# A change to a kernel

A Trainium2 kernel in raw Bass. Each change is traced through the code before it is run; then its result is given, and at the end why.

## The inputs

From the reference program:

~~~python
D_MODEL = 1024
BATCH = 1
SEQ = 256
DEPTH = 1
CTX_LEN = 256
GRID_W = 64
D_CONV = 1024
CONV_W = 3
N_Q_HEADS = 8
N_KV_HEADS = 2
HEAD_DIM = 128
GROUP = N_Q_HEADS // N_KV_HEADS
ROPE_THETA = 10000.0
D_FF = 2816
Q_BLOCK = 128
EPS = 1e-6
N_MOD = 9
Q_W = N_Q_HEADS * HEAD_DIM
KV_W = N_KV_HEADS * HEAD_DIM
PIECE_WIDTHS = (D_CONV, D_CONV, D_CONV, Q_W, KV_W, KV_W, 2 * D_MODEL)
D_IN = int(sum(PIECE_WIDTHS))
SPLITS = tuple(int(s) for s in np.cumsum(PIECE_WIDTHS)[:-1])
DEPTH_2 = 2
CHUNK = 64
A_HEADS = 4
A_WIDTH = D_MODEL
A_HEAD_DIM = A_WIDTH // A_HEADS
CONV_WIDTH = 4
B_HEADS = 8
B_WIDTH = D_MODEL
B_HEAD_DIM = B_WIDTH // B_HEADS
SB_BLOCK = 128
POOL_WINDOWS = (2, 4, 8, 16)
C_GROUPS = len(POOL_WINDOWS)
C_WIDTH = 2 * D_MODEL
C_GROUP_DIM = C_WIDTH // C_GROUPS
N_EVEN = (DEPTH_2 + 1) // 2
N_ODD = DEPTH_2 // 2
EVEN_SPLITS = [A_WIDTH] * 5 + [A_HEADS] * 2 + [B_WIDTH] * 4
EVEN_IN = sum(EVEN_SPLITS)
EVEN_OUT = A_WIDTH + B_WIDTH
ODD_IN = 2 * C_WIDTH
def setup_inputs(seed=0):
    out = dict(first_inputs(seed))
    for name, value in second_inputs(seed + 1).items():
        if name != "x":
            out[name + "_2"] = value
    return out
def setup_inputs(seed=0):
    import zlib
    import numpy as np
    out = dict(_drawn_inputs(seed))
    spreads = {}
    factors = {'q_norm_g': 8.0,
     'k_norm_g': 8.0,
     'post_norm_g_2': 2.909,
     'bias_i_2': 64.0,
     'head_norm_g_2': 4.2}
    for name, (base, spread) in spreads.items():
        noise = np.random.default_rng([zlib.crc32(name.encode()), seed]).standard_normal(out[name].shape)
        drawn = base * np.exp(spread * noise) if base else spread * noise
        out[name] = __import__('jax').numpy.asarray(drawn.astype(out[name].dtype))
    for name, factor in factors.items():
        out[name] = (out[name] * factor).astype(out[name].dtype)
    return out
~~~

## The kernel

This version passes the check below. Parts that the changes do not touch are left out, as marked.

~~~python
from contextlib import ExitStack
import numpy as np
import concourse.bass as bass
from concourse import mybir
F32 = mybir.dt.float32
F32R = mybir.dt.float32r
ALU = mybir.AluOpType
ACT = mybir.ActivationFunctionType
AX = mybir.AxisListType.X
D = 1024
T = 256
DFF = 2816
# ... lines 13 to 70 left out
class Queue:
    def __init__(self, sem):
        self.sem, self.n, self.ops, self.seen = sem, 0, [], {}
    def wait(self, toks):
        for s, v in toks:
            if self.seen.get(id(s), 0) < v:
                self.seen[id(s)] = v
                self.ops.append(lambda e, s=s, v=v: e.wait_ge(s, v))
    def __call__(self, fn, *toks, mark=True):
# ... lines 80 to 84 left out
        self.ops.append(lambda e, s=self.sem: fn(e).then_inc(s, 1))
# ... lines 86 to 91 left out
class Ring:
    def __init__(self, aps, free=()):
        self.aps, self.n, self.free = aps, 0, [list(free) for _ in aps]
    def take(self):
# ... lines 96 to 98 left out
        free = self.free[i]
        self.free[i] = None
        return i, self.aps[i], free
    def give(self, i, *toks):
        self.free[i] = list(toks)
class Act:
    def __init__(self, h, l):
        self.h, self.l, self.tok = h, l, [[] for _ in range(h.shape[1])]
        self.ctx = [[] for _ in range(h.shape[1])]
def build_program(nc, w, out):
    with ExitStack() as ctx:
        def sem(name):
            return ctx.enter_context(nc.semaphore(name))
        def sbuf(st, name, shape, dt=F32):
            return st.enter_context(nc.sbuf_tensor(name, shape, dt))
# ... lines 114 to 119 left out
        C = sbuf(ctx, "C", [128, NCON])
        X = sbuf(ctx, "X", [128, 8, 512])
# ... lines 122 to 128 left out
        RS = sbuf(ctx, "RS", [128, 2, 512])
        MOD = sbuf(ctx, "MOD", [128, 72, 2])
        AM = sbuf(ctx, "AM", [128, 3, 2, 8])
# ... lines 132 to 134 left out
        P = ctx.enter_context(nc.psum_tensor("P", [128, 8, 512], F32))
        def vec(name, i=0, n=1):
            return V[:, VEC[name][0] + i:VEC[name][0] + i + n]
        def con(name, a=0, b=None, rows=128):
            s, e = CON[name]
            return C[0:rows, s + a:(e if b is None else s + b)]
# ... lines 141 to 144 left out
        rs = Ring([RS[:, i, :] for i in range(2)])
        NB = P[:, 7, :]
        nb_free = [[]]
        def load(i, dst, src, q=act):
            q(lambda e: e.dma_start(dst, src).then_inc(s_in[i], 16), mark=False)
            return (s_in[i], 16)
        t_v = load(0, V[:, :], w["vecs"])
        t_c = load(1, C[:, :], w["consts"])
# ... lines 153 to 156 left out
        class Stream:
# ... lines 158 to 164 left out
            def pump(self):
                while self.loaded < len(self.specs) and (
# ... lines 167 to 169 left out
                    src, nk, raw = self.specs[i]
# ... lines 171 to 178 left out
            def prep(self):
                self.pump()
                while (self.split < self.loaded and self.split < self.used + LOOK + 1):
                    i = self.split
                    src, nk, raw = self.specs[i]
# ... lines 184 to 188 left out
                    s, _, free = self.hl.take()
# ... lines 190 to 214 left out
        st = Stream()
        prog = []
        back = []
# ... lines 218 to 233 left out
        def drain():
            while back:
                tick()
        def chunks_of(wt, r0, nk, c0, n=256, raw=False):
            out_ = []
            k = 0
            while k < nk:
                m = min(4, nk - k)
                src = wt[r0 + k * 128:r0 + (k + m) * 128, c0:c0 + n].rearrange("(t p) c -> p t c", p=128)
# ... lines 243 to 245 left out
        def gemm(wt, r0, nk, c0, xa, cols, evict, transposed=True, x0=0):
            specs = chunks_of(wt, r0, nk, c0)
            a, b = cols
            def run():
# ... lines 250 to 254 left out
                for src, m, _ in specs:
                    i, h, l, toks = st.take()
                    pe.wait(toks)
                    for j in range(ng):
                        _, ps, free = slots[j]
                        pe.wait(free)
                        for k in range(m):
# ... lines 262 to 271 left out
                            else:
                                o = ps[:, 0:256]
                                ta = a + j * 128
# ... lines 275 to 277 left out
                            for n, (s_, m_) in enumerate(trip):
                                fin = last and n == 2
# ... lines 280 to 291 left out
        def call(fn):
            prog.append(([], fn))
        def split(src, x, k, cols, toks, then, scale=None):
# ... lines 295 to 297 left out
            def low():
                if scale is None:
                    tl = dve(lambda e: e.tensor_tensor(l, src, h.bitcast(F32), ALU.subtract), th)
                else:
                    tl = dve(lambda e: e.scalar_tensor_tensor(l, src, scale, h.bitcast(F32), ALU.mult,
# ... lines 303 to 305 left out
            late.append(low)
        class Stats:
            def __init__(self, n, cols, lag=1):
                self.n, self.i, self.cols = n, 0, cols
                self.lag, self.m, self.acc = lag, 0, None
                self.o = NB[:, 0:cols]
                self.late = []
            def add(self, srcs, toks):
                s, q, free = sq.take()
                c = 0
                for src, scale in srcs:
                    d = q[:, c:c + src.shape[1]]
                    c += src.shape[1]
                    t = act(lambda e, d=d, src=src, scale=scale: e.activation(d, src, ACT.Square, scale=scale), *toks, *free)
                q = q[:, 0:self.cols]
                self.m += 1
                if self.lag == 1 and self.n == 8:
                    if self.m == 1:
                        self.acc = (s, q, t)
                        return
                    if self.m < 7:
                        s0, q0, t0 = self.acc
                        t = pool(lambda e, q=q: e.tensor_tensor(q0, q0, q, ALU.add), t0, t)
                        sq.give(s, t)
                        self.acc = (s0, q0, t)
                        return
                    if self.m == 7:
                        self.late.append(self.acc)
                        self.n = 3
                self.late.append((s, q, t))
                while len(self.late) > self.lag:
                    self.sum()
            def sum(self):
# ... lines 339 to 341 left out
                    pe.wait(nb_free[0])
                self.t = pe(lambda e, o=self.o: e.matmul(o, con("one"), q, start=f, stop=g), t, t_c)
                sq.give(s, self.t)
                self.i += 1
            def finish(self):
                while self.late:
                    self.sum()
            def rstd(self, dim, src=None, t=None):
                own = src is None
                if own:
                    src, t = self.o, self.t
# ... lines 353 to 363 stand in the diff
            tmp = tmp[:, 0:xap.shape[1]]
            t1 = dve(lambda e, tmp=tmp: e.scalar_tensor_tensor(tmp, xap, scale, r, ALU.mult, ALU.mult), rtok, *xtok, *tf)
            if shift is None:
                th = act(lambda e, tmp=tmp: e.activation(h, tmp, ACT.Copy), t1, *free)
            else:
                th = act(lambda e, tmp=tmp: e.activation(h, tmp, ACT.Identity, bias=shift), t1, *free)
            def low():
                if shift is None:
                    tl = dve(lambda e: e.tensor_tensor(l, tmp, h.bitcast(F32), ALU.subtract), th, *free)
                else:
                    tl = dve(lambda e: e.scalar_tensor_tensor(l, tmp, shift, h.bitcast(F32), ALU.add,
                                                              ALU.subtract), th, *free)
                to[k] += [th, tl]
                ts.give(s, th, tl)
            late.append(low)
        def trail(n):
            while len(late) > n:
                late.pop(0)()
        tsc = act(lambda e: e.activation(SC[:, :], vec("c", 0, 16), ACT.Silu), t_v)
        mod_tok = {}
        acc_free = [[], []]
        mod_todo = []
        def mod_src(g, k):
            src = w["w_mod"][k * 128:k * 128 + 128, g * 1024:g * 1024 + 1024]
            return [(src.rearrange("p (t c) -> p t c", c=256), 4, True)]
        def mods_first():
            for c in range(4):
                specs = []
                for g in (1, 0):
                    for r in (0, 512):
                        src = w["w_mod"][r:r + 512, g * 1024 + c * 256:g * 1024 + c * 256 + 256]
                        specs.append((src.rearrange("(t p) c -> p t c", p=128), 4, True))
                def run(c=c):
                    for g in (1, 0):
                        bi, ps, bf = bg.take()
                        pe.wait([tsc] + bf)
                        for b in range(2):
                            i, a, _, toks = st.take()
# ... lines 402 to 409 left out
                            st.done(i, t)
                        for v in range(2):
                            td = dve(lambda e, ps=ps, v=v, g=g: e.tensor_tensor(
                                MOD[:, 8 * g + 2 * c:8 * g + 2 * c + 2, v], ps[:, v:v + 3:2],
                                vec("bmod", 8 * g + 2 * c, 2), ALU.add), t, t_v)
                            tg = td
                            if g == 1:
                                td = dve(lambda e, v=v: e.scalar_tensor_tensor(
                                    AM[:, 0, v, 2 * c:2 * c + 2], MOD[:, 8 + 2 * c:10 + 2 * c, v], 1.0,
                                    vec("n1", 2 * c, 2), ALU.add, ALU.mult), td)
                        bg.give(bi, tg)
                    mod_tok[0] = mod_tok[1] = am_tok[0] = td
                    first_norm(c)
                prog.append((specs, run))
        def first_norm(c):
            if c == 0:
                stt = Stats(8, 512, 2)
                for k in range(8):
# ... lines 428 to 436 stand in the diff
                hx.tok[k], hx.ctx[k] = [], []
                for v, (a, b), to in ((0, (256, 512), hx.tok), (1, (0, 256), hx.ctx)):
                    normed(X[:, k, a:b], [*x_tok[k], am_tok[0]], r[:, a:b], rt[v], AM[:, 0, v, k:k + 1],
                           mod(0, k, v), k, (a, b), to, am_tok[0])
                    trail(2)
            flush()
            if c == 3:
                rs.give(s, *hx.tok[7], *hx.ctx[7])
        def mod_out(g, ps, vs, t):
            for v in vs:
                t = dve(lambda e, v=v: e.tensor_tensor(
                    MOD[:, 8 * g:8 * g + 8, v], ps[:, v:v + 15:2], vec("bmod", 8 * g, 8), ALU.add), t, t_v)
            mod_tok[g] = t
        def mod_part(g, k, vs):
            specs = mod_src(g, k)
            def run():
                if k == 0:
                    while mod_todo:
                        tick()
                i, a, _, toks = st.take()
                for v in vs:
                    acc = ACC[v]()
                    c = SC[:, 2 * k + v:2 * k + v + 1]
                    if k == 0:
                        t = dve(lambda e, acc=acc, c=c: e.tensor_scalar(acc, a, c, None, ALU.mult), *toks, tsc, *acc_free[v])
                    else:
                        t = dve(lambda e, acc=acc, c=c: e.scalar_tensor_tensor(acc, a, c, acc, ALU.mult, ALU.add), *toks,
                                acc_free[v])
                    acc_free[v] = t if k < 7 else [t]
                st.done(i, t)
                if k == 7:
                    mod_todo.append(g)
                    back.insert(0, mod_sum(g, vs))
            prog.append((specs, run))
        def mod_sum(g, vs):
            yield
            yield
            bi, ps, bf = bg.take()
            for v in vs:
                acc = ACC[v]()
                for j in range(8):
                    t = pe(lambda e, acc=acc, j=j, v=v: e.matmul(
                        ps[:, 2 * j + v:2 * j + v + 1], acc[:, j // 2, (j % 2) * 128:(j % 2) * 128 + 128],
                        con("one", 0, 1), start=True, stop=True), *acc_free[v], *bf)
                acc_free[v] = [t]
            mod_out(g, ps, vs, t)
            bg.give(bi, mod_tok[g])
            mod_todo.remove(g)
        mod_plan = []
        def mod_list(gs):
            for g in gs:
                for k in range(8):
                    mod_plan.append((g, k, (0, 1) if g < 5 else (0,)))
        def more(n):
            for _ in range(n):
                if mod_plan:
                    mod_part(*mod_plan.pop(0))
        def need(*gs):
            for g in gs:
                while g not in mod_tok:
                    tick()
        def mod(i, k, v):
            return MOD[:, 8 * i + k, v:v + 1]
        def scales(n, name, i):
            for v in range(2 if n < 2 else 1):
                t = dve(lambda e, v=v: e.scalar_tensor_tensor(
                    AM[:, n, v, :], MOD[:, 8 * i:8 * i + 8, v], 1.0, vec(name, 0, 8), ALU.add, ALU.mult),
                    mod_tok[i])
            am_tok[n] = t
        am_tok = {}
        gm_tok = {}
        def gates(n, i):
            for v in range(2 - n):
                t = dve(lambda e, v=v: e.tensor_scalar(
                    GM[:, n, v, :], MOD[:, 8 * i:8 * i + 8, v], 0.5, None, ALU.mult), mod_tok[i])
            gm_tok[n] = t
        hx = Act(XH, XL)
        xs = {}
        x_tok = [[t_x, t_cx] for _ in range(8)]
        pe_mark = {"hx": []}
        def norm_mod(n, i, both):
            def run():
                a = 0 if both else 256
                stt = xs.pop("st", None)
                if stt is None:
                    stt = Stats(8, 512 - a)
                    for k in range(8):
                        stt.add([(X[:, k, a:512], 1.0)], x_tok[k])
# ... lines 525 to 552 stand in the diff
        def ffn(win, wout, n, both, hid, square):
            a = 0 if both else 256
            nt = 512 - a
            kept = {}
            hid_free = [[]]
            def ev_a(base):
                def evict(j, ps, tok):
                    s, tmp, free = ts.take()
                    t = act(lambda e: e.activation(tmp[:, 0:nt], ps, ACT.Silu), tok, *free)
                    kept[base + j] = (s, tmp[:, 0:nt], t)
                    return [t]
                return evict
            def ev_b(base, f0):
                def evict(j, ps, tok):
                    s, tmp, t = kept.pop(base + j)
                    t = dve(lambda e: e.tensor_tensor(tmp, tmp, ps, ALU.mult), tok, t)
# ... lines 569 to 572 left out
            def ev_x(m0, f0):
                def evict(j, ps, tok):
                    k = m0 + j
                    toks = []
                    for v, (ca, cb) in ((0, (256, 512)), (1, (0, 256)))[:2 if both else 1]:
                        toks.append(dve(lambda e, v=v, ca=ca, cb=cb: e.scalar_tensor_tensor(
                            X[:, k, ca:cb], ps[:, ca - a:cb - a], GM[:, n, v, k:k + 1], X[:, k, ca:cb],
                            ALU.mult, ALU.add), tok, gm_tok[n], *x_tok[k]))
                    x_tok[k] = toks
# ... lines 582 to 585 left out
            for f0, f1 in ((0, 12), (12, 22)):
                def mark():
                    hid_free[0] = [pe.now()]
                call(mark)
                for f in range(f0, f1, 2):
                    gemm(win, 0, 8, f * 128, lambda: hx, (a, 512), ev_a(f))
                    gemm(win, 0, 8, DFF + f * 128, lambda: hx, (a, 512), ev_b(f, f0))
                if f0 == 0:
                    call(lambda: (need(2 + 6 * n), gates(n, 2 + 6 * n)))
                for m in range(0, 8, 2):
                    gemm(wout, f0 * 128, f1 - f0, m * 128, hid, (0, nt), ev_x(m, f0))
            def end():
                pe_mark["hx"] = [pe.now()]
            call(end)
        def square_of(a):
            def square(k):
                if k == 0:
                    xs["st"] = Stats(8, 512 - a)
# ... lines 604 to 623 left out
        def close():
            ph["st"].close()
        call(open_ffn(1, 512))
        mod_list([2, 3, 4, 5])
        ffn(w["ffn1_w_in"], w["ffn1_w_out"], 0, True, lambda: ph["hid"], square_of(0))
        call(close)
        call(lambda: (need(3, 4), scales(1, "n2", 4)))
        call(norm_mod(1, 3, True))
        m = {}
        def open_mix():
            s = ExitStack()
            ph["st"] = s
# ... lines 636 to 652 left out
        call(open_mix)
        def ev_copy(dst, key, base=0):
            def evict(j, ps, tok):
                t = act(lambda e: e.activation(m[dst][:, base + j, 0:ps.shape[1]], ps, ACT.Copy), tok, *m["f"])
                m[key][base + j] = t
                return [t]
            return evict
        WIN = w["w_in"]
        def qk_norm(heads):
            bi, ps, bf = bg.take()
            for i, (key, ap, gain, rot, res) in enumerate(heads):
                s, q, free = sq.take()
                q = q[:, 0:T]
                t = act(lambda e, q=q, ap=ap: e.activation(q, ap, ACT.Square), m["raw"][key], *free)
                tp = pe(lambda e, q=q, ps=ps, i=i: e.matmul(ps[0:4, 0:T], con("hot", 4 * i, 4 * i + 4), q, start=i == 0,
                                                stop=i == 3), t, *bf)
# ... lines 669 to 678 stand in the diff
                bi, ps, bf = bg.take()
                tp = pe(lambda e: e.matmul(ps[:, 0:T], con("perm"), ap, start=True, stop=True), t, *bf)
                si, tmp, tf = ts.take()
                tmp = tmp[:, 0:T]
                ta = dve(lambda e, tmp=tmp: e.tensor_tensor(tmp, ps[:, 0:T], con("sin"), ALU.mult), tp, *tf)
                bg.give(bi, ta)
                tb = dve(lambda e: e.tensor_tensor(ap, ap, con("cos"), ALU.mult), tp)
                tc = dve(lambda e, tmp=tmp: e.tensor_tensor(ap, ap, tmp, ALU.add), ta, tb)
                ts.give(si, tc)
                m["ready"][res] = tc
            for i, (key, ap, gain, rot, res) in enumerate(heads):
                bi, ps, bf = bg.take()
                tp = pe(lambda e, r=r, ps=ps, i=i: e.matmul(ps[:, 0:T], con("sel", 128 * i, 128 * i + 128, 4), r, start=True,
                                                stop=True), tr, *bf)
                t = dve(lambda e, ap=ap, gain=gain, ps=ps: e.scalar_tensor_tensor(ap, ap, gain, ps[:, 0:T], ALU.mult, ALU.mult), tp)
                bg.give(bi, t)
                if i == 3:
                    rs.give(ri, tp)
                if todo:
                    turned(*todo.pop())
                if rot:
                    todo.append((ap, res, t))
                else:
                    m["ready"][res] = t
                yield
            if todo:
                turned(*todo.pop())
        def attention():
# ... lines 707 to 709 left out
            def score(i):
# ... lines 711 to 713 left out
                tp = pe(lambda e: e.matmul(ps, m["q"][:, h, j * 128:j * 128 + 128], m["k"][:, kv, :],
# ... lines 715 to 717 left out
                t = dve(lambda e: e.tensor_reduce(sm[:, 0:1], ps, AX, ALU.max), tp, *sf)
                t = dve(lambda e: e.tensor_scalar(sm[:, 1:2], sm[:, 0:1], -sc, None, ALU.mult), t)
                pi, p, pf = ts.take()
                t = act(lambda e: e.activation(p, ps, ACT.Exp, bias=sm[:, 1:2], scale=sc, accum_out=sm[:, 2:3]),
                        t, *pf)
                bg.give(bi, t)
                t = dve(lambda e: e.reciprocal(sm[:, 3:4], sm[:, 2:3]), t)
                t = dve(lambda e: e.tensor_scalar(p, p, sm[:, 3:4], None, ALU.mult), t)
                m["sring"].give(si, t)
                held[i] = (pi, p, t)
            def turn(i):
# ... lines 729 to 731 left out
                for c in range(4):
                    tp = pe(lambda e, c=c: e.transpose(ps[:, c * 128:c * 128 + 128], p[:, c * 128:c * 128 + 128],
# ... lines 734 to 742 left out
            def gather(h):
# ... lines 744 to 747 left out
                for c in range(4):
                    tp = pe(lambda e, c=c: e.matmul(o, m["v"][:, c, kv * 128:kv * 128 + 128], pt[:, c, :],
# ... lines 750 to 852 left out
        def ev_ga(base):
            def evict(j, ps, tok):
                k = base + j
                t = act(lambda e: e.activation(X[:, k, 0:T], ps, ACT.Tanh, scale=0.5), tok, *gk["f"])
# ... lines 857 to 861 left out
        call(open_ga)
        for i in range(4):
            gemm(WIN, 0, 8, 5632 + 256 * i, lambda: hx, (256, 512), ev_ga(2 * i))
        call(drain)
        def ev_ma(base):
            def evict(j, ps, tok):
                k = base + j
                g, t = X[:, k, 0:T], gk[k]
                t = dve(lambda e: e.scalar_tensor_tensor(g, g, 1.0, ps, ALU.add, ALU.mult), tok, t)
                t2 = dve(lambda e: e.tensor_tensor(g, g, m["mc"][:, k, :], ALU.add), t, m["mt"][k])
                split(g, m["o2"], k, (0, T), [t2, *m["f"]], lambda tk: None, 0.5)
# ... lines 873 to 877 left out
        call(reuse)
        for i in range(4):
            gemm(w["w_branch_attn"], 0, 8, 256 * i, lambda: m["o"], (0, T), ev_ma(2 * i))
        def marks():
            pe_mark["hx"] = [pe.now()]
        call(marks)
        def ev_res(base):
            def evict(j, ps, tok):
                k = base + j
                t = dve(lambda e: e.scalar_tensor_tensor(X[:, k, 256:512], ps, mod(5, k, 0), X[:, k, 256:512],
                                                         ALU.mult, ALU.add), tok, mod_tok[5], *x_tok[k])
                x_tok[k] = [t]
# ... lines 890 to 892 left out
        for i in range(4):
            gemm(w["w_out"], 0, 8, 256 * i, lambda: m["o2"], (0, T), ev_res(2 * i))
        call(close)
        call(lambda: (need(6, 7), scales(2, "n3", 7)))
        call(norm_mod(2, 6, False))
        call(open_ffn(2, 256))
        mod_list([8])
        ffn(w["ffn2_w_in"], w["ffn2_w_out"], 1, False, lambda: ph["hid"], square_twice)
        call(close)
        def two_norms():
            stt = xs.pop("st")
# ... lines 904 to 929 stand in the diff
                stt.finish()
                s, r, t, _ = stt.rstd(D)
                for k in range(8):
                    hx.tok[k] = []
                    normed(X[:, k, 256:512], x_tok[k], r, t, vec(gain, k), None, k, (256, 512), hx.tok,
                           *pe_mark["hx"])
                    trail(2)
# ... lines 937 to 942 stand in the diff
        def open_even():
            s = ExitStack()
            ph["st"] = s
            f = now()
            e["f"] = f
            e["y"] = Act(sbuf(s, "ZH", [128, 16, T], F32R), sbuf(s, "ZL", [128, 16, T], F32R))
            e["g"] = sbuf(s, "G", [4, 6, 384])
            e["at"] = sbuf(s, "AT", [128, 2, 4])
            e["cv"] = sbuf(s, "CV", [128, 3, T + 3])
            names = ("q", "k", "v", "o", "z")
            e["buf"] = {}
# ... lines 954 to 960 left out
            e["br"] = Ring([X[:, 2 * i:2 * i + 2, 0:256] for i in range(4)], f)
# ... lines 962 to 964 left out
        call(open_even)
        def gate_rows():
            specs = []
            for c in range(2):
                src = WAB[c * 512:c * 512 + 512, 5120:5248].rearrange("(t p) c -> p t c", p=128)
                specs.append((src, 4, False))
            def run():
                fi, ps, free = bg.take()
                pe.wait(free)
                o = ps[0:8, 0:T]
                for c in range(2):
                    i, h, l, toks = st.take()
# ... lines 977 to 984 left out
                    st.done(i, t)
                back.append(gate_chain(fi, ps, t))
            prog.append((specs, run))
        def gate_chain(fi, ps, t):
                G = e["g"]
                ig, lf, t2 = G[:, 0, 128:384], G[:, 1, 128:384], G[:, 2, 128:384]
# ... lines 991 to 995 left out
                ti = dve(lambda en, ps=ps: en.tensor_scalar(ig, ps[0:4, 0:T], bi, None, ALU.add), t, e["gz"])
                yield
                tp = pe(lambda en, tmp=tmp, ps=ps: en.matmul(ps[0:4, T:2 * T], con("id", 4, 8, 8), tmp, start=True, stop=True), tt, ti)
                ts.give(si, tp)
                tf = dve(lambda en, ps=ps: en.tensor_scalar(lf, ps[0:4, T:2 * T], bf, None, ALU.add), tp, e["gz"])
                bg.give(fi, ti, tf)
                ta = act(lambda en: en.activation(t2, lf, ACT.Abs), tf)
                ta = act(lambda en: en.activation(t2, t2, ACT.Exp, scale=-1.0), ta)
                ta = act(lambda en: en.activation(t2, t2, ACT.Ln, bias=1.0), ta)
                yield
                tb = dve(lambda en: en.scalar_tensor_tensor(lf, lf, 0.0, t2, ALU.min, ALU.subtract), ta)
                def doubling(cur, nxt, op, t):
                    for s in (1, 2, 4, 8, 16, 32, 64, 128):
                        if s in (4, 32):
                            yield
                        t = dve(lambda en, a=cur, b=nxt, s=s: en.tensor_tensor(
                            G[:, b, 128:384], G[:, a, 128:384], G[:, a, 128 - s:384 - s], op), t)
                        cur, nxt = nxt, cur
                    return t
                tb = yield from doubling(1, 3, ALU.add, tb)
                tz = dve(lambda en: en.tensor_tensor(t2, ig, G[:, 1, 128:384], ALU.subtract), tb, ti)
                e["arow"] = tz
                tc = dve(lambda en: en.tensor_copy(G[:, 4, 128:384], t2), tz)
                yield
                tc = yield from doubling(4, 3, ALU.max, tc)
                tn = dve(lambda en: en.tensor_scalar(G[:, 4, 128:384], G[:, 4, 128:384], 0.0, -1.0, ALU.max, ALU.mult),
                         tc)
# ... lines 1023 to 1028 stand in the diff
                                                        con("id", 0, 4, 4)), tz, *free)
                t = dve(lambda en, ps=ps: en.tensor_copy(e["at"][:, :, :], ps[:, 0:8].rearrange("p (j h) -> p j h", j=2)), t)
                bg.give(fi, t)
                e["att"] = t
        gate_rows()
        def ev_conv(name, h):
            def evict(j, ps, tok):
                if j == 0:
                    e[name, h] = [*e["buf"][name].take(), []]
                _, b, free, toks = e[name, h]
                ch = (0 if name == "q" else 8) + 2 * h + j
                ci, u, cf = e["cr"].take()
                t0 = act(lambda en: en.activation(u[:, 3:T + 3], ps, ACT.Copy), tok, *cf)
                si, y, sf = ts.take()
                y = y[:, 0:T]
                t0 = t = act(lambda en, y=y: en.activation(y, ps, ACT.Copy, scale=vec("cqk", 48 + ch)), tok, *sf)
                for c in (0, 1, 2):
                    t = dve(lambda en, y=y, c=c: en.scalar_tensor_tensor(y, u[:, c:c + T], vec("cqk", 16 * c + ch), y,
                                                                    ALU.mult, ALU.add), t)
                e["cr"].give(ci, t)
                o = b[:, j, :]
                ta = act(lambda en, y=y: en.activation(o, y, ACT.Tanh, scale=0.5), t, *free)
                t = dve(lambda en, y=y: en.scalar_tensor_tensor(o, o, 1.0, y, ALU.add, ALU.mult), ta)
                ts.give(si, t)
                toks.append(t)
                return [t0]
            return evict
        def ev_plain(name, h, func=ACT.Copy, scale=1.0):
            def evict(j, ps, tok):
                if j == 0:
                    e[name, h] = [*e["buf"][name].take(), []]
                _, b, free, toks = e[name, h]
                t = act(lambda en: en.activation(b[:, j, :], ps, func, scale=scale), tok, *free)
                toks.append(t)
                return [t]
            return evict
        def ev_silu(name, h):
            def evict(j, ps, tok):
                if j == 0:
                    e[name, h] = [*e["buf"][name].take(), []]
                _, b, free, toks = e[name, h]
                o = b[:, j, :]
                ta = act(lambda en: en.activation(o, ps, ACT.Tanh, scale=0.5), tok, *free)
                t = dve(lambda en: en.scalar_tensor_tensor(o, o, 1.0, ps, ALU.add, ALU.mult), ta)
                toks.append(t)
                return [t]
            return evict
        def mlstm(h):
            qi, q, _, qt = e["q", h]
            ki, k, _, kt = e["k", h]
            vi, v, _, vt = e["v", h]
# ... lines 1080 to 1085 stand in the diff
            tm = pe(lambda en: en.matmul(p1[:, T:2 * T], con("sel", 128 * h, 128 * h + 128, 4), G[:, 5, 128:384],
                                         start=True, stop=True))
            wi, wt, wf = e["wr"].take()
            t0 = dve(lambda en: en.tensor_tensor(wt[:, 0:128], p1[:, 0:128], con("nca"), ALU.add), tm, *wf)
            t1 = dve(lambda en: en.tensor_tensor(wt[:, 256:384], p1[:, 128:256], con("nca"), ALU.add), tm)
            a0, a1 = e["at"][:, 0, h:h + 1], e["at"][:, 1, h:h + 1]
            ta = act(lambda en: en.activation(wt[:, 0:128], wt[:, 0:128], ACT.Exp, bias=a0), t0, e["att"])
            tb = act(lambda en: en.activation(wt[:, 128:256], p1[:, 128:256], ACT.Exp, bias=a0), t1)
            tc = act(lambda en: en.activation(wt[:, 256:384], wt[:, 256:384], ACT.Exp, bias=a1), t1)
            ei, ex, ef = e["br"].take()
            td = act(lambda en: en.activation(ex[:, 0, :], p1[:, T:2 * T], ACT.Exp), t1, *ef)
            bg.give(b1, t1, td)
            b2, p2, f2 = bg.take()
            for j in range(2):
                tp = pe(lambda en, j=j: en.matmul(p2[:, 0:T], k[:, j, 0:128], q[:, j, :], start=j == 0, stop=j == 1),
                        *qt, *kt, *f2)
            for j in range(2):
                tp = pe(lambda en, j=j: en.matmul(p2[:, T:T + 128], k[:, j, 128:256], q[:, j, 128:256],
                                                  start=j == 0, stop=j == 1))
            e["buf"]["q"].give(qi, tp)
            e["buf"]["k"].give(ki, tp)
            si, sc, sf = e["sr"].take()
            ts_ = dve(lambda en: en.scalar_tensor_tensor(sc, p2[:, 0:384], 1.0 / 64, wt, ALU.mult, ALU.mult),
                      tp, ta, tb, tc, *sf)
            e["wr"].give(wi, ts_)
            bg.give(b2, ts_)
            yield
            yield
            yield
            b3, p3, f3 = bg.take()
            pe(lambda en: en.matmul(p3[:, 0:T], con("one"), sc[:, 0:T], start=True, stop=False), ts_, *f3, mark=False)
            td2 = pe(lambda en: en.matmul(p3[:, 128:256], con("one"), sc[:, T:384], start=False, stop=True))
# ... lines 1118 to 1133 left out
            t = dve(lambda en, dn=dn: en.reciprocal(dn, dn), t)
            hi, hh, hf = e["br"].take()
            tok = []
            for j in range(2):
                ta = dve(lambda en, dn=dn, j=j: en.scalar_tensor_tensor(hh[:, j, :], p4[:, j * T:j * T + T], 0.5, dn,
# ... lines 1139 to 1150 left out
            for j in range(2):
                s, sqq, sf = sq.take()
                t = act(lambda en, sqq=sqq, j=j: en.activation(sqq[:, 0:T], hh[:, j, :], ACT.Square), tok[j], *sf)
                tp = pe(lambda en, sqq=sqq, j=j: en.matmul(p5[:, 0:T], con("one"), sqq[:, 0:T], start=j == 0,
# ... lines 1155 to 1157 left out
            ri, r, t3, t1 = Stats(1, T).rstd(256, p5[:, 0:T], tp)
# ... lines 1159 to 1170 left out
        def stick(g):
            qi, q, _, qt = e["q", g]
            ki, k, _, kt = e["k", g]
            vi, v, _, vt = e["v", g]
            zi, zg, _, zt = e["z", g]
            heads = []
            for j in range(2):
# ... lines 1178 to 1180 left out
                tp = pe(lambda en, p=p, j=j: en.matmul(p[:, T:384], k[:, j, 128:256], q[:, j, 128:256],
# ... lines 1182 to 1185 left out
                t = act(lambda en, ln=ln: en.activation(ln, ln, ACT.Exp, scale=-1.0), t)
                heads.append([b, p, li, ln, wi, zz, t, tp, wf])
            e["buf"]["q"].give(qi, tp)
            e["buf"]["k"].give(ki, tp)
            for x in heads:
                b, p, li, ln, wi, zz, t, tp, wf = x
                t = act(lambda en, ln=ln: en.activation(ln, ln, ACT.Ln, bias=1.0), t)
                tz = dve(lambda en, zz=zz, p=p: en.tensor_copy(zz, p[:, 0:384]), t, *wf)
                tl = dve(lambda en, ln=ln, p=p: en.scalar_tensor_tensor(ln, p[:, 0:384], 0.0, ln, ALU.max, ALU.add), t)
                bg.give(b, tz, tl)
                for a in (0, T):
                    t1 = dve(lambda en, ln=ln, a=a: en.tensor_tensor(ln[:, a:a + 128], ln[:, a:a + 128], con("m01"),
                                                                     ALU.mult), tl)
                    t2 = dve(lambda en, zz=zz, a=a: en.tensor_tensor(zz[:, a:a + 128], zz[:, a:a + 128], con("nst"),
                                                                     ALU.add), tz)
                x[6] = [t1, t2]
            yield
            yield
            for x in heads:
                b, p, li, ln, wi, zz, t, tp, wf = x
                b2, p2, f2 = bg.take()
                pe(lambda en, p2=p2, ln=ln: en.matmul(p2[:, 0:T], con("tri"), ln[:, 0:T], start=True, stop=False), *t, *f2,
                   mark=False)
                pe(lambda en, p2=p2, ln=ln: en.matmul(p2[:, 128:256], con("one"), ln[:, T:384], start=False, stop=True), mark=False)
                tp = pe(lambda en, p2=p2, ln=ln: en.matmul(p2[:, T:384], con("tri"), ln[:, T:384], start=True, stop=True))
                e["sr"].give(li, tp)
                t = dve(lambda en, zz=zz, p2=p2: en.tensor_tensor(zz, zz, p2[:, 0:384], ALU.subtract), tp)
                bg.give(b2, t)
                x[6] = act(lambda en, zz=zz: en.activation(zz, zz, ACT.Exp), t)
            yield
            yield
            for j, (b, p, li, ln, wi, zz, t, tp, wf) in enumerate(heads):
# ... lines 1218 to 1225 left out
                t = dve(lambda en, tmp=tmp, p3=p3, j=j: en.scalar_tensor_tensor(tmp, p3[:, 0:T], 0.5, zg[:, j, :],
                                                           ALU.mult, ALU.mult), tn, *zt, *sf)
                bg.give(b3, t)
                split(tmp, e["y"], 2 * g + j, (0, T), [t, *e["f"]], lambda tk, si=si: ts.give(si, *tk))
            e["buf"]["v"].give(vi, tn)
            e["buf"]["z"].give(zi, t)
            yield
        LAT = (256, 512)
        for h in range(4):
            gemm(WAB, 0, 8, 256 * h, lambda: hx, LAT, ev_conv("q", h))
            gemm(WAB, 0, 8, 1024 + 256 * h, lambda: hx, LAT, ev_conv("k", h))
# ... lines 1237 to 1243 stand in the diff
            gemm(WAB, 0, 8, c, lambda: hx, LAT, ev_plain("q", g, ACT.Copy, float(128) ** -0.5))
            gemm(WAB, 0, 8, c + 1024, lambda: hx, LAT, ev_plain("k", g))
            gemm(WAB, 0, 8, c + 2048, lambda: hx, LAT, ev_plain("v", g), transposed=False)
            gemm(WAB, 0, 8, c + 3072, lambda: hx, LAT, ev_silu("z", g))
            call(drain)
            call(lambda g=g: back.append(stick(g)))
        call(drain)
        def post(gain, key):
            def evict_of(base):
                def evict(j, ps, tok):
                    k = base + j
# ... lines 1255 to 1271 stand in the diff
                        square_of(256)(k)
                rs.give(s, t1)
            return evict_of, end
        def open_post():
            pe_mark["hx"] = [pe.now()]
            e["kf"] = now()
            e["yb"] = X[:, :, 0:256]
        call(open_post)
        ev, end = post("post0", "yb")
        for i in range(4):
            gemm(w["w_out_ab_2"], 0, 16, 256 * i, lambda: e["y"], (0, T), ev(2 * i))
        call(end)
        call(close)
        call(norm_plain("pre1"))
        o = {}
        def open_odd():
            s = ExitStack()
            ph["st"] = s
# ... lines 1290 to 1298 left out
            o["zt"], o["zf"] = {}, [f for _ in range(4)]
            o["pf"] = [f, f]
        call(open_odd)
        WC = w["w_in_c_2"]
        def ev_pool(g, base):
            def evict(j, ps, tok):
# ... lines 1305 to 1307 left out
                ta = act(lambda en: en.activation(cv[:, 0, 16:16 + T], ps, ACT.Copy), tok, *cf)
                cur, nxt, t, s = 0, 1, ta, 1
                while s < wdw:
                    t = dve(lambda en, a=cur, b=nxt, s=s: en.tensor_tensor(
                        cv[:, b, 16:16 + T], cv[:, a, 16:16 + T], cv[:, a, 16 - s:16 + T - s], ALU.add), t)
# ... lines 1313 to 1318 left out
                t1 = dve(lambda en, y=y, cur=cur: en.tensor_tensor(y[:, 0:n], cv[:, cur, 16:16 + n], con("cnt", off, off + n),
                                                     ALU.mult), t, *sf)
                t2 = dve(lambda en, y=y, cur=cur: en.scalar_tensor_tensor(y[:, n:T], cv[:, cur, 16 + n:16 + T], 1.0 / wdw,
                                                            cv[:, 0, 16 + n:16 + T], ALU.mult, ALU.subtract),
# ... lines 1323 to 1370 left out
        def store():
            for k in range(8):
                sp(lambda en, k=k: en.dma_start(out[k * 128:k * 128 + 128, :], X[:, k, 256:512]).then_inc(s_out, 16),
# ... lines 1374 to 1376 left out
        for specs, _ in prog:
            st.specs += specs
        for _, run in prog:
# ... lines 1380 to 1382 left out
        def _(en):
            sp.play(en)
        @block.scalar
        def _(en):
            act.play(en)
        @block.gpsimd
        def _(en):
            pool.play(en)
        @block.vector
        def _(en):
            dve.play(en)
        @block.tensor
        def _(en):
# ... lines 1396 to 1442 left out
~~~

## The check

Each version is built for the chip and then run in the instruction-level simulator with its race detector on. The run must end, and the outputs must be finite and agree with the reference within bounds. A version can fail by a data race, a semaphore race, a deadlock, NaN or inf, wrong values, a read of memory that it has not written, or a refusal by the build. The simulator fills memory that was never written with NaN and refuses most reads of bytes that still belong to an earlier tile.

## Change 1, to the kernel above

~~~diff
--- before.py
+++ after.py
@@ -353,11 +353,13 @@
                 n = src.shape[1]
                 s, r, free = rs.take()
                 r = r[:, 0:n]
-                t2 = act(lambda e, r=r, src=src: e.activation(r, src, ACT.Sqrt, scale=1.0 / dim, bias=con("eps")), t, t_c, *free)
+                t2 = act(lambda e, r=r, src=src: e.activation(r, src, ACT.Ln, scale=1.0 / dim, bias=con("eps")), t, t_c, *free)
                 if own:
                     nb_free[0] = [t2]
-                t3 = dve(lambda e, r=r: e.reciprocal(r, r), t2)
+                t3 = root(r, t2)
                 return s, r, t3, t2
+        def root(r, t):
+            return act(lambda e: e.activation(r, r, ACT.Exp, scale=-0.5), t)
         def normed(xap, xtok, r, rtok, scale, shift, k, cols, to, *free):
             h, l = XH[:, k, cols[0]:cols[1]], XL[:, k, cols[0]:cols[1]]
             s, tmp, tf = ts.take()
@@ -428,9 +430,9 @@
                     stt.add([(X[:, k, :], 1.0)], x_tok[k])
                 stt.finish()
                 s, r, free = rs.take()
-                t = act(lambda e, r=r: e.activation(r, NB, ACT.Sqrt, scale=1.0 / D, bias=con("eps")), stt.t, t_c, *free)
+                t = act(lambda e, r=r: e.activation(r, NB, ACT.Ln, scale=1.0 / D, bias=con("eps")), stt.t, t_c, *free)
                 nb_free[0] = [t]
-                rt = [dve(lambda e, a=a, r=r: e.reciprocal(r[:, a:a + 256], r[:, a:a + 256]), t) for a in (256, 0)]
+                rt = [root(r[:, a:a + 256], t) for a in (256, 0)]
                 xs["r"] = (s, r, rt)
             s, r, rt = xs["r"]
             for k in (2 * c, 2 * c + 1):
@@ -525,28 +527,20 @@
                 stt.finish()
                 free = pe_mark["hx"]
                 s, r, f = rs.take()
-                t = act(lambda e: e.activation(r[:, a:512], NB[:, 0:512 - a], ACT.Sqrt, scale=1.0 / D,
+                t = act(lambda e: e.activation(r[:, a:512], NB[:, 0:512 - a], ACT.Ln, scale=1.0 / D,
                                                bias=con("eps")), stt.t, t_c, *f)
                 nb_free[0] = [t]
                 halves = ((0, (256, 512), hx.tok), (1, (0, 256), hx.ctx))[:2 if both else 1]
-                rt = [dve(lambda e, c=c: e.reciprocal(r[:, c[0]:c[1]], r[:, c[0]:c[1]]), t)
-                      for _, c, _ in (halves if n == 0 else halves[:1])]
+                rt = [root(r[:, c[0]:c[1]], t) for _, c, _ in halves]
                 for k in range(8):
                     hx.tok[k], hx.ctx[k] = [], []
                 def one(k, v, c, to, tr):
                     normed(X[:, k, c[0]:c[1]], x_tok[k], r[:, c[0]:c[1]], tr, AM[:, n, v, k:k + 1],
                            mod(i, k, v), k, c, to, am_tok[n], mod_tok[i], *free)
                     trail(2)
-                if n == 0:
+                for (v, c, to), tr in zip(halves, rt):
                     for k in range(8):
-                        for (v, c, to), tr in zip(halves, rt):
-                            one(k, v, c, to, tr)
-                else:
-                    for v, c, to in halves:
-                        if v == 1:
-                            rt = [dve(lambda e, c=c: e.reciprocal(r[:, c[0]:c[1]], r[:, c[0]:c[1]]), t)]
-                        for k in range(8):
-                            one(k, v, c, to, rt[0])
+                        one(k, v, c, to, tr)
                 flush()
                 rs.give(s, *hx.tok[7], *hx.ctx[7])
             return run
@@ -669,10 +663,10 @@
                 sq.give(s, tp)
             ri, r, rf = rs.take()
             r = r[0:4, 0:T]
-            t = act(lambda e, r=r, ps=ps: e.activation(r, ps[0:4, 0:T], ACT.Sqrt, scale=1.0 / 128, bias=con("eps", rows=4)), tp,
+            t = act(lambda e, r=r, ps=ps: e.activation(r, ps[0:4, 0:T], ACT.Ln, scale=1.0 / 128, bias=con("eps", rows=4)), tp,
                     *rf)
             bg.give(bi, t)
-            tr = dve(lambda e, r=r: e.reciprocal(r, r), t)
+            tr = root(r, t)
             yield
             todo = []
             def turned(ap, res, t):
@@ -904,26 +898,28 @@
             stt.finish()
             s1, r1, f1 = rs.take()
             s2, r2, f2 = rs.take()
-            r1, r2 = r1[:, 0:T], r2[:, 0:T]
-            t = act(lambda e, r1=r1: e.activation(r1, NB[:, 0:T], ACT.Sqrt, scale=1.0 / D, bias=con("eps")), stt.t, *f1)
-            ta = dve(lambda e, r1=r1: e.reciprocal(r1, r1), t)
-            t = dve(lambda e, r2=r2, r1=r1: e.tensor_tensor(r2, r1, r1, ALU.mult), ta, *f2)
-            t = dve(lambda e, r2=r2: e.scalar_tensor_tensor(r2, NB[:, T:2 * T], 1.0 / D, r2, ALU.mult, ALU.mult), t)
+            r1, l1, r2 = r1[:, 0:T], r1[:, T:2 * T], r2[:, 0:T]
+            t = act(lambda e: e.activation(l1, NB[:, 0:T], ACT.Ln, scale=1.0 / D, bias=con("eps")), stt.t, *f1)
+            t2 = act(lambda e, r2=r2: e.activation(r2, l1, ACT.Exp, scale=-1.0), t, *f2)
+            ta = act(lambda e, r1=r1: e.activation(r1, l1, ACT.Exp, scale=-0.5), t)
+            t = dve(lambda e, r2=r2: e.scalar_tensor_tensor(r2, NB[:, T:2 * T], 1.0 / D, r2, ALU.mult, ALU.mult), t2)
             nb_free[0] = [t]
-            t = act(lambda e, r2=r2: e.activation(r2, r2, ACT.Sqrt, bias=con("eps")), t)
-            for k in range(8):
-                x_tok[k] = [dve(lambda e, r1=r1, k=k: e.scalar_tensor_tensor(
-                    X[:, k, 256:512], X[:, k, 256:512], vec("fin", k), r1, ALU.mult, ALU.mult), ta)]
-                if k == 1:
-                    tb = dve(lambda e, r2=r2: e.reciprocal(r2, r2), t)
-            rs.give(s1, x_tok[7][0])
+            t = act(lambda e, r2=r2: e.activation(r2, r2, ACT.Ln, bias=con("eps")), t)
+            t = dve(lambda e, r2=r2, r1=r1: e.tensor_tensor(r2, r2, r1, ALU.mult), root(r2, t), ta)
             for k in range(8):
                 hx.tok[k] = []
-                normed(X[:, k, 256:512], x_tok[k], r2, tb, vec("pre0", k), None, k, (256, 512), hx.tok,
-                       *pe_mark["hx"])
+                normed(X[:, k, 256:512], [*x_tok[k], gg[0]], r2, t, AM[:, 2, 1, k:k + 1], None, k, (256, 512),
+                       hx.tok, *pe_mark["hx"])
                 trail(2)
             flush()
             rs.give(s2, *hx.tok[7])
+            back.append(final_x(s1, r1, ta))
+        def final_x(s, r, t):
+            for k in range(8):
+                x_tok[k] = [dve(lambda e, k=k: e.scalar_tensor_tensor(
+                    X[:, k, 256:512], X[:, k, 256:512], vec("fin", k), r, ALU.mult, ALU.mult), t, *x_tok[k])]
+                yield
+            rs.give(s, x_tok[7][0])
         def norm_plain(gain):
             def run():
                 stt = xs.pop("st")
@@ -937,6 +933,10 @@
                 flush()
                 rs.give(s, *hx.tok[7])
             return run
+        gg = []
+        def gain_twice():
+            gg.append(dve(lambda e: e.tensor_tensor(AM[:, 2, 1, :], vec("fin", 0, 8), vec("pre0", 0, 8), ALU.mult)))
+        call(gain_twice)
         call(two_norms)
         e = {}
         WAB = w["w_in_ab_2"]
@@ -1023,6 +1023,8 @@
                 tm = dve(lambda en: en.tensor_tensor(G[:, 5, 128:384], G[:, 4, 128:384], G[:, 1, 128:384],
                                                      ALU.subtract), tn)
                 e["rows"] = tm
+                yield
+                yield
                 fi, ps, free = bg.take()
                 for j in range(2):
                     t = pe(lambda en, ps=ps, j=j: en.transpose(ps[:, 4 * j:4 * j + 4], G[:, 2, 128 + 128 * j:256 + 128 * j],
@@ -1080,6 +1082,8 @@
             oi, og, _, ot = e["o", h]
             zi, zg, _, zt = e["z", h]
             G = e["g"]
+            while "att" not in e:
+                yield
             b1, p1, f1 = bg.take()
             tp = pe(lambda en: en.matmul(p1[:, 0:T], con("sel", 128 * h, 128 * h + 128, 4), G[:, 4, 128:384],
                                          start=True, stop=True), e["rows"], *f1)
@@ -1237,7 +1241,8 @@
             gemm(WAB, 0, 8, 2048 + 256 * h, lambda: hx, LAT, ev_plain("v", h), transposed=False)
             gemm(WAB, 0, 8, 3072 + 256 * h, lambda: hx, LAT, ev_plain("o", h, ACT.Tanh, 0.5))
             gemm(WAB, 0, 8, 4096 + 256 * h, lambda: hx, LAT, ev_silu("z", h))
-            call(drain)
+            if h:
+                call(drain)
             call(lambda h=h: back.append(mlstm(h)))
         for g in range(4, 8):
             c = 5128 + 256 * (g - 4)
@@ -1255,17 +1260,18 @@
                     if k == 0:
                         e["st"] = Stats(8, T)
                         e["yt"] = {}
-                    t = dve(lambda en: en.tensor_copy(e[key][:, k, :], ps), tok, *e["kf"])
+                    e["st"].add([(ps, 1.0)], [tok])
+                    t = act(lambda en: en.activation(e[key][:, k, :], ps, ACT.Copy, scale=vec(gain, k)), tok,
+                            *e["kf"])
                     e["yt"][k] = t
-                    e["st"].add([(e[key][:, k, :], 1.0)], [t])
                     return [t]
                 return evict
             def end():
                 e["st"].finish()
                 s, r, t, _ = e["st"].rstd(D)
                 for k in range(8):
-                    t1 = dve(lambda en, k=k: en.scalar_tensor_tensor(e[key][:, k, :], e[key][:, k, :], vec(gain, k), r,
-                                                                     ALU.mult, ALU.mult), t, e["yt"][k])
+                    t1 = dve(lambda en, k=k: en.tensor_tensor(e[key][:, k, :], e[key][:, k, :], r, ALU.mult), t,
+                             e["yt"][k])
                     x_tok[k] = [dve(lambda en, k=k: en.tensor_tensor(X[:, k, 256:512], X[:, k, 256:512],
                                                                      e[key][:, k, :], ALU.add), t1, *x_tok[k])]
                     if gain == "post0":
~~~

### Trace

1. The hunks in order.
- `rstd`: ScalarE `Sqrt` becomes `Ln`, VectorE `reciprocal` becomes `root`, a ScalarE `Exp` with scale -0.5. It touches an RS slot and NB or a passed PSUM slice.
- `first_norm`: the same on two halves of `r`, columns 256:512 and 0:256.
- `norm_mod`: the same; one loop, half by half, replaces two branches.
- `qk_norm`: the same on `r[0:4, 0:T]`, read by PE.
- `two_norms`: both RS slots, new slice `l1`, a product gain in `AM[:, 2, 1, :]`; scaling of X moves into generator `final_x`.
- `gain_twice`: writes `AM[:, 2, 1, :]`.
- `gate_chain`: two yields before its bank take.
- `mlstm`: waits by `while "att" not in e`.
- The h loop: `drain` is skipped at h = 0.
- `post`: statistics straight from PSUM, eviction by ScalarE with the gain, one factor fewer in `end`.

2. `root`. It sits at the level of `normed`, so all callers see it in the closure, and they run from `prog` after definition. Its lambda holds `r`, the argument of `root` itself, so a comprehension cannot rebind it. The arithmetic is exp(-0.5·ln(v/dim + eps)) = (v/dim + eps)^(-1/2), as before. The argument of `Ln` is at least eps, since v is a sum of squares, so no log of zero occurs. The skill page on ScalarE has measured errors of hundreds of ULP for exp at most, about 2e-5 relative; this is small.

3. Does the in-place `Exp` race with the `Ln` before it? `act(..., t)` waits on ScalarE's own semaphore for the `Ln`. The readers `normed` (DVE) and the `sel` matmul (PE) receive the `Exp` token, `rt[v]` or `tr`. NB is released with the `Ln` token, and the `Exp` reads only RS. In `qk_norm` `bg.give(bi, t)` is likewise the last PSUM read. This closes.

4. `first_norm`: `for a in (256, 0)` makes `rt[0]` the half 256:512, and the consumer pairs v = 0 with `(256, 512)`. The order matches.

5. `norm_mod`: for n = 1 there are two halves and two tokens. First trip v = 0, k = 0, middle v = 0, k = 7, then v = 1, k = 0 to 7. `hx.tok[k], hx.ctx[k]` are cleared before any trip. `rs.give(s, *hx.tok[7], *hx.ctx[7])` follows `flush()`, so the last readers of both halves are included. For n = 2, `halves[:1]` and r columns 256:512 agree, and `hx.ctx[7]` is empty.

6. `two_norms`, memory. An RS slot is 512 wide, so `r1[:, T:2 * T]` is columns 256:512 of it, and the tuple's right side is evaluated first. The `Ln` into `l1` waits `*f1`, covering the whole slot; the `Exp` into r1 comes later and waits `t`. The write of r2 waits `*f2`. The DVE read of `NB[:, T:2 * T]` waits `t2`, which waits the `Ln` read of `NB[:, 0:T]`. So the two engines do not meet in bank 7, and `nb_free[0] = [t]` covers both.

7. `two_norms`, values. With A = ms1 + eps, r2 = 1/A, then r2 = ms2/A, then (ms2/A + eps)^(-1/2), multiplied by r1 = A^(-1/2). `normed` computes X · AM · r2, with AM = fin·pre0. The old route was X·fin·r1, then times r2·pre0. These agree. The multiply waits `root(r2, t)` and `ta`, both emitted before it.

8. `AM[:, 2, 1, :]`: does anyone else own it? AM is [128, 3, 2, 8]; `scales` runs `range(2 if n < 2 else 1)`, so for n = 2 only v = 0 is written, and `norm_mod(2, 6, False)` reads only v = 0. `gain_twice` gives no token for V, but the DVE queue waited `t_v` in the first modulation sums. It is called before `two_norms`, and each reader waits `gg[0]`.

9. `final_x` writes X in place on DVE. Can it overtake the reads by `normed`? It waits only `ta` and the old `x_tok[k]`. The read t1 of `X[:, k]` is followed by `th` on ScalarE, which waits t1, and `low` on DVE waits `th`. `flush()` emits all eight lows before `back.append(final_x(...))`. DVE therefore has waited past each read before it can meet the write. The ScalarE squares on X precede `stt.t`, hence `ta`. This closes without relying on issue order.

10. Does anyone read X, columns 256:512, before it is scaled? The mLSTM ring `e["br"]` and `yb` use `X[..., 0:256]`. The next user shown is `end`, which adds to X with `*x_tok[k]`. Several `call(drain)` lie between, and `drain` runs `while back: tick()`. The tokens then are those of `final_x`.

11. RS slot s1 stays taken until `final_x` ends, eight yields later. The next `rs.take` is in `mlstm(0)`'s `rstd`, after `"att"` and at least three more yields. `gate_chain` itself shows two plain yields around its gate values, two in each doubling, one between them and two new ones: nine or more. `final_x` was appended earlier, so oldest-first and equal-share ticking both finish it in time. The lines of `tick` are left out. The release token `x_tok[7][0]` is the last DVE read of r1; VectorE is strict FIFO by the Trainium skill's TensorE page, so the earlier seven are done too.

12. A bank held longer? `gate_rows` takes `fi` and `gate_chain` gives it after `tf`. If ticks serve the oldest generator only, `final_x` goes first and `fi` is held about eight ticks more. The bank ring, `take` and the ticks per gemm are left out. The new guard `while "att" not in e: yield` is needed only if generators advance together. This stays a possible risk, not a finding.

13. Skipped `drain` at h = 0. `mlstm(0)` enters `back` while the chain may run; its guard stands before `bg.take()`, `e["rows"]` and `e["att"]`, so it holds no new bank while idle. The h = 1 `drain` ends both, because the chain itself is in `back`. Every token names an instruction already emitted, so queue order gives no cycle. During h = 1 the projection buffers take a second slot each before h = 0 may have given its first; ring depths are left out. The third take, at h = 2, comes after that drain.

14. The new yields in `gate_chain`: no bank is held across them, and `G[:, 2]`, `G[:, 4]`, `G[:, 5]` have no later writer shown. `e["att"]` is set at the end, after `at` is written, and `mlstm` waits it on ScalarE.

15. `post`: `Square` waits `[tok]`; `Copy` with `scale=vec(gain, k)` is the form `ev_conv` uses, and a [128,1] scale is legal for ACTIVATE. It writes SBUF `yb`, waiting `*e["kf"]` and `tok`. The returned token `t` is the later ScalarE instruction on a strict FIFO engine, so the bank is freed after both reads. The statistics remain those of the ungained value, and `end` multiplies by r: y·gain·r, as before. `t1` waits the `Exp` token and `yt[k]`. The same function serves the second post norm.

16. No fault follows from the printed lines. The riskiest new access is the deferred write of X in `final_x`, closed by `low` waiting `th` and by `flush()` before the append. What remains open is ring holding under a `tick` and `take` that are not printed. The forecast is a pass.

Verdict before the run: it passes the check (chance of passing: 80 in 100).

### Result

The version failed with a data race.

~~~text
RaceCondition: Single-core race (core 0)
READ(AM) without proper synchronization with prior op WRITE(AM) which is DVE instruction #270, but this READ is only synchronized with DVE instructions through #268.
Prior Instruction I-4116 : DVE TensorScalarPtr out=[dt.float32@AM_set+16:[[48, 128], [1, 8]]] in=[dt.float32@MOD_set+64:[[144, 128], [2, 8]], 1, dt.float32@V_set+8:[[268, 128], [1, 8]]] op0=AluOpType.add reverse0=False op1=AluOpType.mult reverse1=False apply_transpose=False is_tensor_scalar_addr=False is_scalar_tensor_tensor=True is_tensor_tensor_scan=False negate_second_output=False  update:S[s_dve]++1
Current Instruction I-4119 : DVE TensorScalarPtr wait:S[s_act]>=154 out=[dt.float32@TS_set+1024:[[3072, 128], [1, 256]]] in=[dt.float32@X_set+256:[[4096, 128], [1, 256]], dt.float32@AM_set+16:[[48, 128], [1, 1]], dt.float32@RS_set+768:[[1024, 128], [1, 256]]] op0=AluOpType.mult reverse0=False op1=AluOpType.mult reverse1=False apply_transpose=False is_tensor_scalar_addr=False is_scalar_tensor_tensor=True is_tensor_tensor_scan=False negate_second_output=False  update:S[s_dve]++1
~~~

## Trying a fix

DVE instruction #270, I-4116, writes `AM_set+16`: with 48 elements per partition that is `AM[:, 1, 0, :]`, the v = 0 pass of `scales(1, "n2", 4)`. I-4119 is `t1` of `normed` in `norm_mod(1, 3, True)`, reading that gain at k = 0. Its only wait is `s_act` >= 154, which orders DVE through #268. `normed` gives `t1` only `rtok`, `xtok` and `tf`; `one` passes `am_tok[n]` in `free`, which reaches only `th` and `low`. Formerly `rtok` was the DVE `reciprocal`, issued after `scales`, so waiting for it covered the gain. `rt = [root(...)]` made it a ScalarE token. The repair must make `t1` wait for `am_tok[n]`, through `xtok` as in `first_norm` and `two_norms`. The same line serves n = 2; `norm_plain` takes its gain from `V`.

~~~diff
--- before.py
+++ after.py
@@ -536,5 +536,5 @@
                     hx.tok[k], hx.ctx[k] = [], []
                 def one(k, v, c, to, tr):
-                    normed(X[:, k, c[0]:c[1]], x_tok[k], r[:, c[0]:c[1]], tr, AM[:, n, v, k:k + 1],
+                    normed(X[:, k, c[0]:c[1]], [*x_tok[k], am_tok[n]], r[:, c[0]:c[1]], tr, AM[:, n, v, k:k + 1],
                            mod(i, k, v), k, c, to, am_tok[n], mod_tok[i], *free)
                     trail(2)
~~~

`am_tok[n]` belongs to the last pass of `scales`, so waiting for its count on `s_dve` covers both gain rows, for n = 1 and n = 2. The write is already queued on DVE, so the wait closes no cycle and takes no slot. The other printed readers of `root` results wait for their own operands. Open risks are later ones: RS slots under `final_x`, projection buffers without the first `drain`, and the left-out mLSTM tail. A pass is likelier than not. Chance of passing: 80 in 100.

The patched version passed the check.

The run confirms the cause and the cure: with `am_tok[n]` in `xtok` the whole change passes, though the patched version was not run on a chip. No hunk is given up, and `am_tok[n]` also stays in `free` for `th` and `low`. The forecast's "covers both gain rows, for n = 1 and n = 2" is loose by a row: for n = 2, `scales` writes only v = 0. For this check, no other printed place needs mending.

## Why change 1 failed

The deciding rule, for the race detector: on VectorE a read after a write needs a wait or an explicit drain; the Trainium skill's VectorE page says that the per-op DRAIN does not make a same-engine read-after-write safe. Before the change the `reciprocal` token on `s_dve` supplied that wait by accident, since it counted the earlier `scales` writes too.

On the chip this pair is unclear: the page measured stale scalars between consecutive ops, and one intervening op removed it. Here the v = 1 write of `scales` likely stands between. `scales(2, ...)` makes one write, so that later call is more exposed (not run).

The trace in hindsight. Step 5 was the failing place. It checked halves, tokens and the slot release in `norm_mod`, but never followed `am_tok[n]` from the call into `normed`. Step 3 noted that `normed` now receives the `Exp` token and closed on `r` alone. It did not ask what the removed `reciprocal` had ordered besides `r`. Step 16 then said that no fault follows from the printed lines, which was false, and named `final_x` as the riskiest access.

The contrast was in the diff and its surroundings: `first_norm` passes `[*x_tok[k], am_tok[0]]`, and `two_norms` passes `[*x_tok[k], gg[0]]`, both in `xtok`. Step 8 saw the second. The patched version gives `norm_mod` the same form.

Steps 11 and 15 rest completion on strict FIFO queues. Their conclusions hold: the engine works in order, and a token's value on the engine's semaphore counts every earlier increment.

To carry over. When a producer moves from one engine to another, list what its old token ordered besides its own result. Then check that each operand of the instructions that waited for that token, and of later ones on their queues, per-partition scalars included, is still ordered after its write: by a wait of the reading instruction or of an earlier one on its queue, for the writer's token or for a token that is itself ordered after the write, or, where both run on one engine, by an explicit drain between them.
